# A change to a kernel

A Trainium2 kernel in Tile for eight cores. Each change is traced through the code before it is run; then its result is given, and at the end why.

## The inputs

From the reference program:

~~~python
D_MODEL = 1024
BATCH = 1
SEQ = 2048
DEPTH = 1
D_MIX = D_MODEL
GROUP_W = D_MIX // 4
HEAD_DIM = 64
SC_WIDTH = GROUP_W
SC_KERNEL = 3
CF_WIDTH = GROUP_W
CF_KERNEL = 31
POOL_WIDTH = GROUP_W
POOL_WINDOWS = (2, 4, 8, 16)
POOL_GROUPS = len(POOL_WINDOWS)
POOL_GW = POOL_WIDTH // POOL_GROUPS
NSA_HEADS = GROUP_W // HEAD_DIM
NSA_KV_DIM = HEAD_DIM
CMP_BLOCK = 32
CMP_STRIDE = 16
CMP_HIDDEN = 256
SLC_BLOCK = 64
SLC_TOPN = 16
WIN = 512
Q_BLOCK = 128
ROPE_THETA = 10000.0
N_EXPERTS = 16
N_GROUPS = 4
EXPERTS_PER_GROUP = N_EXPERTS // N_GROUPS
TOPK_GROUP = 1
TOP_K = 2
D_EXPERT = 512
MOE_BLOCK = 256
DN_ALPHA = (2 * DEPTH) ** 0.25
DN_BETA = (8 * DEPTH) ** -0.25
LN_EPS = 1e-5
NEG = -1e30
FORCE = 1e4
IN_WIDTH = sum(IN_SIZES)
kernel_name = "hymba_style_conv_pool_nsa_moe_deepnorm"
~~~

The reference program's inputs, by name, type and shape, before any split over the cores:

~~~text
x: bfloat16 [1, 2048, 1024]
w_in: bfloat16 [1, 1024, 2188]
conv_a_w: bfloat16 [1, 3, 256]
conv_b_w: bfloat16 [1, 31, 256]
conv_b_b: bfloat16 [1, 256]
cf_ln_g: bfloat16 [1, 256]
cf_ln_b: bfloat16 [1, 256]
pool_w: bfloat16 [1, 4, 64, 64]
pool_scale: bfloat16 [1, 256]
cmp_pe_k: bfloat16 [1, 32, 64]
cmp_pe_v: bfloat16 [1, 32, 64]
cmp_k_w1: bfloat16 [1, 2048, 256]
cmp_k_w2: bfloat16 [1, 256, 64]
cmp_v_w1: bfloat16 [1, 2048, 256]
cmp_v_w2: bfloat16 [1, 256, 64]
w_out: bfloat16 [1, 1024, 1024]
ln1_g: bfloat16 [1, 1024]
ln1_b: bfloat16 [1, 1024]
ln2_g: bfloat16 [1, 1024]
ln2_b: bfloat16 [1, 1024]
router_w: bfloat16 [1024, 16]
router_bias: bfloat16 [16]
moe_w_gate: bfloat16 [1, 16, 1024, 512]
moe_w_up: bfloat16 [1, 16, 1024, 512]
moe_w_down: bfloat16 [1, 16, 512, 1024]
~~~

## The kernel

This version passes the check below. Parts that the changes do not touch are left out, as marked.

~~~python
import numpy as np
import ml_dtypes
import concourse.bass as bass
import concourse.tile as tile
from concourse import mybir
BF = mybir.dt.bfloat16
F32 = mybir.dt.float32
I32 = mybir.dt.int32
F16 = mybir.dt.float16
ALU = mybir.AluOpType
ACTF = mybir.ActivationFunctionType
AX = mybir.AxisListType
GROUPS = [list(range(8))]
NEG = -1.0e30
ALPHA = 2.0 ** 0.25
EPS = 1e-5
USC = 1.0 / 64
NI = 6
BIG = float(2 ** 20)
CAP = 128.0 * NI
DBG = None
def input_shard_spec():
    return {}
def _tables():
# ... lines 25 to 37 left out
    iota = np.tile(ar(128)[None, :], (128, 1))
# ... lines 39 to 53 left out
    for c in range(8):
# ... lines 55 to 67 left out
        A = np.ones((128, 2, 32)); Bt = np.zeros((128, 2, 32)); bef = np.zeros((128, 2, 32))
# ... lines 69 to 98 left out
    per = np.concatenate([per, np.tile(iv[:, None, :], (1, 128, 1)).astype(np.float32)], 2)
# ... lines 100 to 112 left out
def kernel(tc, ins, outs):
    nc = tc.nc
    out = outs[0]
    V, S, G, T, Y = nc.vector, nc.scalar, nc.gpsimd, nc.tensor, nc.sync
# ... lines 117 to 123 left out
    x1all = nc.dram_tensor("x1all", [2048, 1024], BF)
    ysend = nc.dram_tensor("ysend", [2176, 1024], BF)
    yrecv = [nc.dram_tensor("yrecv%d" % j, [1024, 1024], BF) for j in range(2)]
    P = tc.sbuf_pool(name="pers", bufs=1)
    PS = tc.psum_pool(name="ps", bufs=1)
    with P as pp, PS as ps:
        def mm_t(name="mm"):
            return ps.tile([128, 512], F32, name=name, tag="mm", bufs=2)
        def at_t(name="at"):
            return ps.tile([128, 512], F32, name=name, tag="at", bufs=2)
        def tp_t(name="tp"):
            return ps.tile([128, 1024], BF, name=name, tag="tp", bufs=2)
        def pt(shape, dt, name):
            return pp.tile(shape, dt, name=name)
# ... lines 138 to 145 left out
        def pct(shape, dt, name):
            return pcp.tile(shape, dt, name=name)
        def p1t(shape, dt, name):
            return p1.tile(shape, dt, name=name)
        def p2t(shape, dt, name):
            return p2.tile(shape, dt, name=name)
        def wt(shape, dt, name, bufs=2):
            return wp.tile(shape, dt, name=name, bufs=bufs)
        def behind(op, other, why="order on the engine"):
            tc.add_manual_dep(op.ins, other.ins.name, mybir.DependencyInfo(mybir.DependencyClass.NoSync, mybir.DependencyReason.SCHED_ONLY), reason=why)
# ... lines 156 to 166 left out
        NPER = per.shape[2]
# ... lines 168 to 185 left out
        def cut(n):
            nonlocal o
            r = pr[:, o:o + n]
            o += n
            return r
# ... lines 191 to 205 left out
        def load_win(a, b):
            w_ = pct([128, 8, b - a], BF, "win%d" % a)
            last_win[0] = Y.dma_start(out=w_[:], in_=wsrc[:, :, a:b])
            chunks[(a, b)] = w_
        def win(k, a, b):
            for (lo, hi), w_ in chunks.items():
                if lo <= a and b <= hi:
                    return w_[:, k, a - lo:b - lo]
# ... lines 214 to 228 left out
        KA = p1t([128, 16, 128], BF, "KA")
        KW = p1t([128, 2, 5, 128], BF, "KW")
        KD = p1t([128, 2, 128], BF, "KD")
# ... lines 232 to 240 left out
        def late_loads():
            load_win(0, 768)
            ld = [Y.dma_start(out=wout[:], in_=ins["w_out"][0].rearrange("(k p) f -> p k f", p=128))]
            for i, nm in enumerate(("ln1_g", "ln1_b")):
                ld.append(Y.dma_start(out=lnv[:, i, :], in_=ins[nm][0].partition_broadcast(128)))
            ld.append(Y.dma_start(out=rw[:], in_=ins["router_w"][:, :].rearrange("(k p) e -> p k e", p=128)))
            ld.append(Y.dma_start(out=rb[:], in_=ins["router_bias"][:].partition_broadcast(128)))
            return ld + [last_win[0]]
# ... lines 249 to 260 left out
        V.tensor_scalar(out=xT[:, :, 0, 0:32], in0=th4[:, :, 0, :], scalar1=hmask, scalar2=None, op0=ALU.mult)
        V.tensor_copy(out=xT[:, :, 1, 0:32], in_=th4[:, :, 1, :])
# ... lines 263 to 266 left out
        V.tensor_copy(out=smT[:], in_=t[:, 0:136].rearrange("p (c k) -> p c k", c=2)[:, :, 0:67])
        peT = smT[:, 0, 35:67]
        pace = [None]
        def proj(ps_ap, lhs, halo):
            for k in range(8):
                mm = T.matmul(ps_ap, lhsT=lhs(k), rhs=(xT[:, k, :, :] if halo else xT[:, k, :, 32:160]), start=(k == 0), stop=(k == 7))
                if pace[0] is not None:
                    behind(mm, pace[0], "in step with the maxima")
        wks = pct([128, 8, 2, 64], BF, "wks")
        V.tensor_copy(out=wks[:], in_=chunks[(1792, 2188)][:, :, 128:384].rearrange("p k (a b) -> p k a b", b=128)[:, :, :, 0:64])
        mkv = p1t([128, 544], BF, "mkv")
        V.memset(mkv[:, 0:264], 0.0)
        mk = mkv[:, 0:264].rearrange("p (j t) -> p j t", t=132)[:, :, 0:128]
        pk = mm_t()
        proj(pk[:, 0:320], lambda k: win(k, 1792, 1920), True)
        kcT = pct([128, 2, 160], BF, "kcT")
        V.tensor_copy(out=kcT[:], in_=pk[:, 0:320].rearrange("p (j t) -> p j t", j=2))
# ... lines 284 to 291 left out
        V.tensor_tensor(out=t1[:], in0=ksw[:], in1=cosT, op=ALU.mult)
        V.tensor_tensor(out=t2[:], in0=pr2[:, 0:256], in1=sinT, op=ALU.mult)
        V.tensor_tensor(out=mk, in0=t1[:].rearrange("p (j t) -> p j t", j=2), in1=t2[:].rearrange("p (j t) -> p j t", j=2), op=ALU.add)
        gts = p1t([128, 2, 12], F32, "gts")
        mv = mkv[:, 264:528].rearrange("p (j f) -> p j f", j=2)
        for j in range(2):
            pv = mm_t()
# ... lines 299 to 303 left out
            S.activation(out=gts[:, j, :], in_=pv[:, 128:140], func=ACTF.Tanh, scale=0.5)
        V.memset(mkv[:, 264:528].rearrange("p (a b) -> p a b", b=66)[:, :, 64:66], 1.0)
        V.tensor_scalar(out=gts[:], in0=gts[:], scalar1=0.5, scalar2=0.5, op0=ALU.mult, op1=ALU.add)
        V.tensor_copy(out=KD[0:64], in_=mk[0:64])
        V.tensor_copy(out=KW[64:128, :, 4, :], in_=mk[64:128])
        blkT = pct([128, 32, 16], BF, "blkT")
        for j in range(2):
            for a in range(2):
                V.tensor_tensor(out=blkT[:, a * 16:(a + 1) * 16, j * 8:(j + 1) * 8],
                                in0=kcT[:, j, 16 + 16 * a:144 + 16 * a].rearrange("p (i b) -> p b i", b=16),
                                in1=peT[:, a * 16:(a + 1) * 16].unsqueeze(2).to_broadcast([128, 16, 8]), op=ALU.add)
        hidT = pct([128, 2, 2, 16], BF, "hidT")
        for kv in range(2):
# ... lines 317 to 325 left out
        for kv in range(2):
            for m in range(2):
                T.matmul(pc[kv * 64:kv * 64 + 64, 0:16], lhsT=cw2[:, kv, m, :], rhs=hidT[:, kv, m, :], start=(m == 0), stop=(m == 1))
        mkvw = V.tensor_scalar(out=mkv[:, 528:544], in0=pc[:, 0:16], scalar1=0.5, scalar2=None, op0=ALU.mult)
        dg = pct([128, 2, 34, 128], BF, "dg")
        def taps(ks, eng, after=None):
            for k in ks:
                for c in range(2):
                    sc2 = 1.0 if k < 3 else 0.5 / USC
                    tp = eng.tensor_scalar(out=dg[:, c, k, :], in0=ident, scalar1=smT[:, c, k:k + 1], scalar2=sc2, op0=ALU.mult, op1=ALU.mult)
                    if after is not None:
                        tc.add_manual_dep(tp.ins, after.ins.name, mybir.DependencyInfo(mybir.DependencyClass.Sync, mybir.DependencyReason.DATA), reason="behind the kv columns")
        akv = p1t([128, 8, 544], BF, "akv")
        with tc.collective(replica_groups=GROUPS, shared_outs=[akv[:]], sems=1) as cc:
            (recv,) = cc.sems
            inc = cc.remote_dma_broadcast_einops(akv[:], mkv[:], remote_sem=recv, repeat="R p f -> S p R f")
            for ld in late_loads():
                tc.add_manual_dep(ld.ins, cc.last_trigger.ins.name, mybir.DependencyInfo(mybir.DependencyClass.Sync, mybir.DependencyReason.DATA), reason="after the kv send")
# ... lines 344 to 348 left out
        QN = p1t([64, 2, 4, 128], BF, "QN")
        QS = p1t([128, 2, 4, 128], BF, "QS")
        QW = p1t([128, 2, 4, 128], BF, "QW")
# ... lines 352 to 354 left out
        for hp in range(2):
# ... lines 356 to 365 left out
            for hh in range(2):
# ... lines 367 to 370 left out
                S.copy(out=QN[:, :, h, :], in_=r3(qn[src, :]))
        yT = p1t([128, 10, 2, 128], BF, "yT")
        def w1t(shape, dt, name, bufs=2):
            return w1.tile(shape, dt, name=name, bufs=bufs)
        kcn = p1t([128, 128], BF, "kcn")
        V.tensor_copy(out=kcn[:, 0:64].rearrange("p (r i) -> p r i", i=8), in_=akv[:, :, 528:536])
# ... lines 377 to 381 left out
        V.tensor_copy(out=vcn[:], in_=t[:, 64:128])
        VW = p1t([128, 2, 4, 66], BF, "VW")
        avf = akv[:].rearrange("p r f -> p (r f)")
        def reg(eng, i, hi):
            return eng.value_load(ivt[0:1, i:i + 1], min_val=0, max_val=hi)
        KMAX = 7 * 544 + 132
# ... lines 388 to 397 left out
        VS = p1t([128, 15, 66], BF, "VS")
        for st in range(15):
            G.tensor_copy(out=VS[:, st, :], in_=avf[:, bass.ds(gs[st] + 264, 66)])
        jr = [reg(T, 15 + st, 1) for st in range(7)]
        ydT = yT
        att = {}
        u2 = pct([128, 2, 2, 160], F16, "u2")
# ... lines 405 to 413 left out
        def conv(j):
# ... lines 415 to 418 left out
            for c in range(2):
                for k in range(31):
                    tp = T.matmul(pb[:, c * 128:(c + 1) * 128], lhsT=u2[:, c, j, k + 2:k + 130], rhs=dg[:, c, 3 + k, :], start=False, stop=(c == 1 and k == 30), skip_group_check=True)
                    tc.add_manual_dep(tp.ins, pace[0].ins.name, mybir.DependencyInfo(mybir.DependencyClass.NoSync, mybir.DependencyReason.SCHED_ONLY), reason="in step with the maxima")
# ... lines 423 to 443 left out
            for a in range(4):
                T.transpose(t[:, a * 128:(a + 1) * 128], yb[:, a // 2, (a % 2) * 128:(a % 2) * 128 + 128], ident)
            V.tensor_copy(out=yT[:, 2:4, j, :], in_=t[:, 0:256].rearrange("p (c t) -> p c t", c=2))
            S.copy(out=yT[:, 8:10, j, :], in_=t[:, 256:512].rearrange("p (c t) -> p c t", c=2))
        dds = []
        def pooling():
# ... lines 450 to 473 left out
        def pool_mix():
            for c in range(2):
                dd = dds[c]
                py = mm_t()
                T.matmul(py[:, 0:256], lhsT=pw[:, c, :], rhs=dd[:].rearrange("p j t -> p (j t)"), start=True, stop=True)
                S.activation(out=yT[:, 4 + c].rearrange("p j t -> p (j t)"), in_=py[:, 0:256], func=ACTF.Copy, scale=smT[:, c, 34:35])
                yield
        def short_conv():
            for c in range(2):
# ... lines 483 to 498 left out
                for k in range(3):
                    T.matmul(pcv[:, 0:256], lhsT=dg[:, c, k, :], rhs=ua[:, :, 30 + k:158 + k], start=(k == 0), stop=(k == 2))
                V.tensor_tensor(out=yT[:, c].rearrange("p j t -> p (j t)"), in0=ab[:], in1=pcv[:, 0:256], op=ALU.mult)
                yield
        def fillers():
            yield from pooling()
            yield from conv(0)
            yield from pool_mix()
            yield from short_conv()
            yield from conv(1)
        filler = fillers()
        def fill(at):
            pace[0] = at
            next(filler, None)
        acc2 = ps.tile([128, 2, 512], F32, name="acc2", tag="acc2", bufs=1)
        def att_cmp(j):
            psc = acc2[:, j]
            T.matmul(psc, lhsT=ident, rhs=cmk[:, j, :].unsqueeze(1).to_broadcast([128, 4, 128]), start=True, stop=False, skip_group_check=True)
            for h in range(4):
                T.matmul(psc[:, h * 128:(h + 1) * 128], lhsT=QN[:, j, h, :], rhs=kcn[0:64, :], start=False, stop=(h == 3), skip_group_check=True)
# ... lines 519 to 561 left out
            V.tensor_tensor(out=fc[:], in0=rc[:], in1=g3[:, :, 0], op=ALU.mult)
            V.tensor_tensor(out=yd[:], in0=poc[:, 0:256].rearrange("p (h d) -> p h d", h=4), in1=fc[:].unsqueeze(2).to_broadcast([128, 4, 64]), op=ALU.mult)
            att[j] = (yd, g3, selb)
        MS = p1t([128, 4, 15, 2], F32, "MS")
        def qsel(st, rows):
            return QS[rows, 1] if st >= 7 else QS[rows, bass.ds(jr[st], 1)].rearrange("p o h t -> p (o h) t")
        def pass1(steps):
            for st in steps:
                pq = at_t()
                for h in range(4):
                    mmk = T.matmul(pq[:, h * 128:(h + 1) * 128], lhsT=qsel(st, slice(0, 128))[:, h, :], rhs=KA[:, st, :], start=True, stop=True)
                V.tensor_reduce(out=MS[:, :, st, :], in_=pq[:].rearrange("p (h b t) -> p h b t", h=4, t=64), axis=AX.X, op=ALU.max)
                fill(mmk)
        sel1 = p1t([128, 46], F32, "sel1")
        V.memset(sel1[:, 0:16], NEG)
        def att_max(j):
# ... lines 578 to 590 left out
            for w_ in range(2):
                pq = at_t()
                T.matmul(pq[:], lhsT=ident, rhs=tri.unsqueeze(1).to_broadcast([128, 4, 128]), start=True, stop=False, skip_group_check=True)
                for h in range(4):
                    if w_ == 0:
# ... lines 596 to 600 left out
            tmp = w1t([128, 4, 30], F32, "mtmp", 2)
            V.tensor_tensor(out=tmp[:, :, 0:2 * ns], in0=MS[:, :, 0:ns, :].rearrange("p h s b -> p h (s b)"), in1=selb[:, 0:2 * ns].unsqueeze(1).to_broadcast([128, 4, 2 * ns]), op=ALU.add)
            mx = w1t([128, 2, 4], F32, "mx", 2)
            V.tensor_reduce(out=mx[:, 0, :], in_=tmp[:, :, 0:2 * ns], axis=AX.X, op=ALU.max)
            tmpw = w1t([128, 4, 4], F32, "mtmpw", 2)
            V.tensor_tensor(out=tmpw[:], in0=Mw[:], in1=twv[:, j, :].unsqueeze(1).to_broadcast([128, 4, 4]), op=ALU.add)
            V.tensor_reduce(out=mx[:, 1, :], in_=tmpw[:], axis=AX.X, op=ALU.max)
            V.tensor_tensor(out=mx[:], in0=mx[:], in1=Md[:], op=ALU.max)
            V.tensor_scalar(out=mx[:], in0=mx[:], scalar1=-1.0, scalar2=None, op0=ALU.mult)
            AUG = w1t([128, 4, 128], BF, "AUG", 2)
            G.memset(AUG[:], 0.0)
            V.tensor_tensor(out=AUG[:, :, 0:4], in0=twv[:, j, :].unsqueeze(1).to_broadcast([128, 4, 4]), in1=mx[:, 1, :].unsqueeze(2).to_broadcast([128, 4, 4]), op=ALU.add)
            V.tensor_copy(out=AUG[:, :, 4], in_=mx[:, 1, :])
            V.tensor_tensor(out=AUG[:, :, 64:64 + 2 * ns], in0=selb[:, 0:2 * ns].unsqueeze(1).to_broadcast([128, 4, 2 * ns]), in1=mx[:, 0, :].unsqueeze(2).to_broadcast([128, 4, 2 * ns]), op=ALU.add)
            V.tensor_copy(out=AUG[:, :, 96], in_=mx[:, 0, :])
            t = tp_t()
# ... lines 617 to 620 left out
        def scores(lhs, rhs, mask, v, acc, first, last):
            pq = at_t()
            T.matmul(pq[:], lhsT=lhs, rhs=rhs, start=True, stop=mask is None, skip_group_check=True)
            if mask is not None:
                T.matmul(pq[:], lhsT=ident, rhs=mask.unsqueeze(1).to_broadcast([128, 4, 128]), start=False, stop=True, skip_group_check=True)
            pe = w1t([128, 512], BF, "pe", 4)
            S.activation(out=pe[:], in_=pq[:], func=ACTF.Exp)
            for h in range(4):
                T.matmul(acc[:, h * 65:(h + 1) * 65], lhsT=pe[:, h * 128:(h + 1) * 128], rhs=v,
                         start=(first and h == 0), stop=last, skip_group_check=True)
        def settle(j, acc, w_):
# ... lines 632 to 636 left out
            yt = w1t([128, 4, 64], F32, "yt")
            V.tensor_tensor(out=yt[:], in0=a3[:, :, 0:64], in1=rs[:].unsqueeze(2).to_broadcast([128, 4, 64]), op=ALU.mult)
            if w_ == 1:
                G.tensor_tensor(out=yd[:], in0=yd[:], in1=yt[:], op=ALU.add)
# ... lines 641 to 644 left out
            for c in range(2):
                T.transpose(t[:, c * 128:(c + 1) * 128], ydb[:, c * 128:(c + 1) * 128], ident)
            V.tensor_copy(out=yT[:, 6:8, j, :], in_=t[:, 0:256].rearrange("p (c t) -> p c t", c=2))
        def window(j):
            acc = mm_t()
            Q = QW[:, j].rearrange("p h t -> p (h t)")
            for b in range(5):
                scores(KW[:, j, b, :], Q, wtriT if b == 0 else triT if b == 4 else None,
                       VW[:, j, b, 0:65] if b < 4 else mv[:, j, 66:131], acc, b == 0, b == 4)
            settle(j, acc, 1)
        def own_block(j):
            scores(KD[:, j, :], QS[:, j].rearrange("p h t -> p (h t)"), triT, mv[:, j, 0:65], acc2[:, j], True, False)
        def blocks(steps):
            for st in steps:
                ac = acc2[:, 1] if st >= 7 else acc2[:, bass.ds(jr[st], 1)].rearrange("p o f -> p (o f)")
                scores(KA[:, st, :], qsel(st, slice(0, 128)).rearrange("p h t -> p (h t)"), None, VS[:, st, 0:65], ac, False, st in (6, 14))
# ... lines 661 to 674 left out
        def p_e(shape, dt, name):
            return pep.tile(shape, dt, name=name)
# ... lines 677 to 679 left out
        def load_expert(dst, w_, eid):
            res = []
            for t_, nm in zip(dst, ("moe_w_gate", "moe_w_up", "moe_w_down")):
                res.append(Y.dma_start(out=t_[:, w_], in_=ins[nm][0, bass.ds(eid, 1), :, :].rearrange("o (k p) f -> p (o k) f", p=128)))
            return res
        tab = pt([128, 16, 2], F32, "tab")
        G.tensor_copy(out=tab[:, :, 0], in_=iota16)
        G.tensor_copy(out=tab[:, :, 1], in_=ms[:, 16:17].to_broadcast([128, 16]))
        zt = pt([128, 512], BF, "zt")
        G.memset(zt[:], 0.0)
# ... lines 690 to 695 left out
        for b in range(2):
            loads.append(Y.dma_start(out=ysend[:, b * 512:(b + 1) * 512].rearrange("(a p) f -> p a f", p=128), in_=zt[:].unsqueeze(1).to_broadcast([128, 17, 512])))
        for ld in loads:
            tc.add_manual_dep(ld.ins, wkv.ins.name, mybir.DependencyInfo(mybir.DependencyClass.Sync, mybir.DependencyReason.DATA), reason="after kv gather")
        x1 = pt([128, 2, 1024], BF, "x1")
        gate = pt([128, 2, 16], F32, "gate")
        def layer_norm(z, gi, dst):
            st = wt([128, 2, 6], F32, "st")
# ... lines 704 to 716 left out
        V.tensor_scalar(out=rbh[:], in0=rb[:], scalar1=0.5, scalar2=None, op0=ALU.add)
        def mix(pz, j, ks, start, stop):
            for c in range(2):
                for i, k in enumerate(ks):
                    T.matmul(pz[c][:], lhsT=yT[:, k, j, :], rhs=wout[:, k if k < 8 else k - 6, c * 512:(c + 1) * 512],
                             start=(start and i == 0), stop=(stop and i == len(ks) - 1), skip_group_check=True)
        def outmix_a(j):
            pz = [mm_t() for c in range(2)]
            for a in range(2):
                for c in range(2):
                    T.matmul(pz[c][:], lhsT=(alh, all_)[a], rhs=xo[:, j, c * 512:(c + 1) * 512], start=(a == 0), stop=False, skip_group_check=True)
            mix(pz, j, (2, 3, 8, 9, 4, 5, 0, 1), False, False)
            return pz
        def outmix(j, pz):
            z = w1t([128, 1024], F32, "z", 1)
            x1l = w1t([128, 1024], BF, "x1l", 1)
            st = w1t([128, 2, 6], F32, "st")
            mix(pz, j, (6, 7), False, True)
            H = [slice(c * 512, (c + 1) * 512) for c in range(2)]
            for c in range(2):
                V.bn_stats(out=st[:, c, :], in_=pz[c][:])
            ag = w1t([128, 2], F32, "ag")
            V.bn_aggr(out=ag[:], in_=st[:])
            r = w1t([128, 2], F32, "lnr")
            V.tensor_scalar(out=r[:, 0:1], in0=ag[:, 1:2], scalar1=EPS, scalar2=None, op0=ALU.add)
            G.tensor_tensor(out=r[:, 0:1], in0=r[:, 0:1], in1=mhalf, op=ALU.pow)
            for c in range(2):
                V.scalar_tensor_tensor(out=z[:, H[c]], in0=pz[c][:], scalar=ag[:, 0:1], in1=lnv[:, 0, H[c]], op0=ALU.subtract, op1=ALU.mult)
            pl = pz[0]
            x1T = w1t([128, 2, 8, 128], BF, "x1T", 1)
            for c in range(2):
                V.scalar_tensor_tensor(out=z[:, H[c]], in0=z[:, H[c]], scalar=r[:, 0:1], in1=lnv[:, 1, H[c]], op0=ALU.mult, op1=ALU.add)
                S.copy(out=x1[:, j, H[c]], in_=z[:, H[c]])
                V.tensor_tensor(out=x1l[:, H[c]], in0=z[:, H[c]], in1=x1[:, j, H[c]], op=ALU.subtract)
                t = tp_t()
                for a, src in enumerate((x1[:, j, H[c]], x1l[:, H[c]])):
                    for k in range(4):
                        T.transpose(t[:, a * 512 + k * 128:a * 512 + (k + 1) * 128], src[:, k * 128:(k + 1) * 128], ident)
                    (V.tensor_copy if a else S.copy)(out=x1T[:, a, c * 4:c * 4 + 4].rearrange("p k t -> p (k t)"), in_=t[:, a * 512:(a + 1) * 512])
                    for k in range(4):
                        T.matmul(pl[:, 0:16], lhsT=x1T[:, a, c * 4 + k, :], rhs=rw[:, c * 4 + k, :], start=(k == 0 and a == 0 and c == 0), stop=(k == 3 and a == 1 and c == 1))
            th = w1t([128, 16], F32, "rth")
            S.activation(out=th[:], in_=pl[:, 0:16], func=ACTF.Tanh, scale=0.5)
            bi_ = w1t([128, 24], F32, "bia")
            V.scalar_tensor_tensor(out=bi_[:, 0:16], in0=th[:], scalar=0.5, in1=rbh[:], op0=ALU.mult, op1=ALU.add)
            aff = w1t([128, 16], F32, "aff")
            V.tensor_scalar(out=aff[:], in0=th[:], scalar1=0.5, scalar2=0.5, op0=ALU.mult, op1=ALU.add)
            b4 = bi_[:, 0:16].rearrange("p (g e) -> p g e", e=4)
            hi_ = w1t([128, 4, 2], F32, "hi_")
            lo_ = w1t([128, 4, 2], F32, "lo_")
            V.tensor_tensor(out=hi_[:], in0=b4[:, :, 0:4:2], in1=b4[:, :, 1:4:2], op=ALU.max)
            V.tensor_tensor(out=lo_[:], in0=b4[:, :, 0:4:2], in1=b4[:, :, 1:4:2], op=ALU.add)
            gs = w1t([128, 16], F32, "gs")
            g8 = w1t([128, 8], F32, "g8")
            V.memset(gs[:, 4:16], -3.0e30)
            V.tensor_tensor(out=gs[:, 0:4], in0=hi_[:, :, 0], in1=hi_[:, :, 1], op=ALU.add)
            V.tensor_tensor(out=lo_[:, :, 0], in0=lo_[:, :, 0], in1=lo_[:, :, 1], op=ALU.max)
            V.memset(g8[:, 1:8], -3.0e30)
            V.tensor_tensor(out=gs[:, 0:4], in0=gs[:, 0:4], in1=lo_[:, :, 0], op=ALU.max)
            V.memset(bi_[:, 16:24], -3.0e30)
            V.tensor_reduce(out=g8[:, 0:1], in_=gs[:, 0:4], axis=AX.X, op=ALU.max)
            V.match_replace(out=gs[:], in_to_replace=g8[:], in_values=gs[:], imm_value=-2.0e38)
            V.tensor_scalar(out=gs[:, 0:4], in0=gs[:, 0:4], scalar1=-2.0e38, scalar2=-1.0e30, op0=ALU.not_equal, op1=ALU.mult)
            V.tensor_tensor(out=b4, in0=b4, in1=gs[:, 0:4].unsqueeze(2).to_broadcast([128, 4, 4]), op=ALU.add)
            e8 = w1t([128, 8], F32, "e8")
            V.max(out=e8[:], in_=bi_[:])
            V.memset(e8[:, 2:8], -3.0e30)
            bj = w1t([128, 24], F32, "bj")
            V.match_replace(out=bj[:], in_to_replace=e8[:], in_values=bi_[:], imm_value=-2.0e38)
            wsum = w1t([128, 1], F32, "wsum")
            V.scalar_tensor_tensor(out=aff[:], in0=bj[:, 0:16], scalar=-2.0e38, in1=aff[:], op0=ALU.is_equal, op1=ALU.mult, accum_out=wsum[:])
            V.reciprocal(out=wsum[:], in_=wsum[:])
            V.tensor_scalar(out=gate[:, j, :], in0=aff[:], scalar1=wsum[:], scalar2=None, op0=ALU.mult)
        agate = pt([128, 2, 8, 16], F32, "agate")
        def exchange(j):
            with tc.collective(replica_groups=GROUPS, shared_outs=[agate[:, j], x1all[j * 1024:(j + 1) * 1024, :]], sems=2) as cc:
                r0, r1 = cc.sems
                dst = x1all[j * 1024:(j + 1) * 1024, :]
                i1 = cc.remote_dma_broadcast_einops(dst.rearrange("(R p) f -> p R f", R=8), x1[:, j, :], remote_sem=r1, repeat="R p f -> S p R f")
                i0 = cc.remote_dma_broadcast_einops(agate[:, j], gate[:, j, :], remote_sem=r0, repeat="R p e -> S p R e")
                cc.wait_inc(r0, i0, acquire=[agate[:, j]])
                cc.wait_inc(r1, i1, acquire=[dst])
        window(0)
        window(1)
        own_block(0)
        own_block(1)
        blocks(range(7))
        settle(0, acc2[:, 0], 0)
        mixed = outmix_a(0)
        outmix(0, mixed)
        exchange(0)
        blocks(range(7, 15))
        settle(1, acc2[:, 1], 0)
        mixed = outmix_a(1)
        outmix(1, mixed)
        exchange(1)
        if DBG:
            DBG("yT", yT[:]); DBG("mkv", mkv[:]); DBG("x1", x1[:]); DBG("gate", gate[:])
        w1_cm.__exit__(None, None, None)
        p1_cm.__exit__(None, None, None)
        p2_cm = tc.sbuf_pool(name="ph2", bufs=1, side="right", reuse_waits="tile")
        p2 = p2_cm.__enter__()
        wp_cm = tc.sbuf_pool(name="work2", bufs=2, side="right", reuse_waits="tile")
        wp = wp_cm.__enter__()
        agp = agate[:].rearrange("p j r e -> p (j r) e").rearrange("p t e -> p e t")
        mem = p2t([128, 16, 16], BF, "mem")
        V.tensor_scalar(out=mem[:], in0=agp, scalar1=0.0, scalar2=None, op0=ALU.is_gt)
        memb = p2t([128, 16, 16], BF, "memb")
        V.tensor_scalar(out=memb[:], in0=agp, scalar1=0.0, scalar2=BIG, op0=ALU.is_gt, op1=ALU.mult)
        on16 = p2t([128, 256], F32, "on16")
        V.memset(on16[:], 1.0)
        pm_ = mm_t()
        memf = mem[:].rearrange("p e t -> p (e t)")
        T.matmul(pm_[:, 256:512], lhsT=ones, rhs=memf, start=True, stop=True)
        T.matmul(pm_[:, 0:256], lhsT=ustr, rhs=memf, start=True, stop=False)
        T.matmul(pm_[:, 0:256], lhsT=ident, rhs=memb[:].rearrange("p e t -> p (e t)"), start=False, stop=True)
        cum = p2t([128, 16, 16], F32, "cum")
        V.tensor_tensor_scan(out=cum[:].rearrange("p e t -> p (e t)"), data0=on16[:], data1=pm_[:, 256:512], initial=0.0, op0=ALU.mult, op1=ALU.add)
        se = p2t([128, 17], F32, "se")
        V.memset(se[:, 0:1], 0.0)
        V.tensor_copy(out=se[:, 1:17], in_=cum[:, :, 15])
        nti = p2t([128, 16], I32, "nti")
        V.scalar_tensor_tensor(out=nti[:], in0=se[:, 1:17], scalar=127.0, in1=se[:, 0:16], op0=ALU.add, op1=ALU.subtract)
        V.tensor_scalar(out=nti[:], in0=nti[:], scalar1=-128, scalar2=None, op0=ALU.bitwise_and)
        ntf = p2t([128, 8, 2], F32, "ntf")
        V.tensor_copy(out=ntf[:].rearrange("p c e -> p (c e)"), in_=nti[:])
        base = p2t([128, 8, 2], F32, "base")
        V.memset(base[:], 0.0)
        V.tensor_copy(out=base[:, :, 1], in_=ntf[:, :, 0])
        st8 = p2t([128, 5, 8], F32, "st8")
        keep, spc, sic, nte, fst = [st8[:, i, :] for i in range(5)]
        own = p2t([128, 8], F32, "own")
        exc = p2t([128, 8], F32, "exc")
        spare = p2t([128, 8], F32, "spare")
        xic = p2t([128, 8], F32, "xic")
        V.tensor_copy(out=nte, in_=ntf[:, :, 0])
        V.tensor_tensor(out=own[:], in0=ntf[:, :, 0], in1=ntf[:, :, 1], op=ALU.add)
        V.tensor_scalar(out=keep, in0=own[:], scalar1=CAP, scalar2=None, op0=ALU.min)
        V.tensor_scalar(out=fst, in0=keep, scalar1=256.0, scalar2=None, op0=ALU.max)
        V.tensor_tensor(out=exc[:], in0=own[:], in1=keep, op=ALU.subtract)
        V.tensor_scalar(out=spare[:], in0=fst, scalar1=-1.0, scalar2=CAP, op0=ALU.mult, op1=ALU.add)
        V.tensor_tensor_scan(out=xic[:], data0=on16[:, 0:8], data1=exc[:], initial=0.0, op0=ALU.mult, op1=ALU.add)
        V.tensor_tensor_scan(out=sic, data0=on16[:, 0:8], data1=spare[:], initial=0.0, op0=ALU.mult, op1=ALU.add)
        V.tensor_tensor(out=spc, in0=sic, in1=spare[:], op=ALU.subtract)
        xs = p2t([128, 8], F32, "xs")
        V.tensor_tensor(out=xs[:], in0=xic[:], in1=exc[:], op=ALU.subtract)
        me = p2t([128, 5, 1], F32, "me")
        V.tensor_copy(out=me[:], in_=st8[:, :, bass.ds(vpid, 1)])
        kp_, sp_, si_, ne_, fs_ = [me[:, i, :] for i in range(5)]
        Qa = p2t([128, 16, 16], F32, "Qa")
        R = p2t([128, 16, 16], F32, "R")
        fl = lambda ap: ap.rearrange("p e t -> p (e t)")
        bc = lambda ap: ap.unsqueeze(2).to_broadcast([128, 16, 16])
        V.tensor_tensor(out=fl(Qa[:]), in0=pm_[:, 0:256], in1=fl(cum[:]), op=ALU.add)
        bs = p2t([128, 16], F32, "bs")
        V.tensor_tensor(out=bs[:], in0=base[:].rearrange("p c e -> p (c e)"), in1=se[:, 0:16], op=ALU.subtract)
        km1 = p2t([128, 1], F32, "km1")
        V.scalar_tensor_tensor(out=km1[:], in0=fs_, scalar=1.0, in1=sp_, op0=ALU.add, op1=ALU.subtract)
        xs2 = xs[:].unsqueeze(2).to_broadcast([128, 8, 2])
        rk = p2t([128, 8, 2], F32, "rk")
        V.tensor_scalar(out=rk[:], in0=xs2, scalar1=km1[:], scalar2=-CAP - BIG, op0=ALU.add, op1=ALU.add)
        rkf = rk[:].rearrange("p c e -> p (c e)")
        V.tensor_tensor(out=rkf, in0=rkf, in1=bs[:], op=ALU.add)
        lob = p2t([128, 8, 2], F32, "lob")
        V.tensor_scalar(out=lob[:], in0=xs2, scalar1=sp_, scalar2=km1[:], op0=ALU.max, op1=ALU.add)
        code = p2t([128, 16, 16], F32, "code")
        V.tensor_tensor(out=R[:], in0=Qa[:], in1=bc(rkf), op=ALU.add)
        V.tensor_tensor(out=code[:], in0=R[:], in1=bc(lob[:].rearrange("p c e -> p (c e)")), op=ALU.is_ge)
        V.tensor_tensor(out=code[:], in0=code[:], in1=R[:], op=ALU.mult)
        qw = p2t([128, 2, 16], F32, "qw")
        bw = p2t([128, 2], F32, "bw")
        V.tensor_scalar(out=bw[:], in0=bs[:, bass.ds(vpid * 2, 2)], scalar1=1.0 - BIG, scalar2=None, op0=ALU.add)
        V.tensor_tensor(out=qw[:], in0=Qa[:, bass.ds(vpid * 2, 2), :], in1=bw[:].unsqueeze(2).to_broadcast([128, 2, 16]), op=ALU.add)
        V.scalar_tensor_tensor(out=qw[:], in0=qw[:], scalar=CAP, in1=qw[:], op0=ALU.is_le, op1=ALU.mult)
        cw_ = code[:, bass.ds(vpid * 2, 2), :]
        V.scalar_tensor_tensor(out=cw_, in0=qw[:], scalar=0.0, in1=cw_, op0=ALU.max, op1=ALU.add)
        cd = p2t([128, 2, 16], F32, "cd")
        ct = code[:].rearrange("p e t -> p t e")
        V.tensor_reduce(out=cd[:, 0, :], in_=ct, axis=AX.X, op=ALU.max)
        V.tensor_reduce(out=cd[:, 1, :], in_=ct, axis=AX.X, op=ALU.add)
        V.tensor_tensor(out=cd[:, 1, :], in0=cd[:, 1, :], in1=cd[:, 0, :], op=ALU.subtract)
        ci = p2t([128, 2, 32], I32, "ci")
        V.tensor_scalar(out=ci[:, 0, :], in0=cd[:].rearrange("p k t -> p (k t)"), scalar1=-1.0, scalar2=None, op0=ALU.add)
        V.tensor_scalar(out=ci[:, 1, :], in0=ci[:, 0, :], scalar1=7, scalar2=None, op0=ALU.logical_shift_right)
        V.tensor_scalar(out=ci[:, 0, :], in0=ci[:, 0, :], scalar1=127, scalar2=None, op0=ALU.bitwise_and)
        cf = p2t([128, 2, 32], F32, "cf")
        V.tensor_copy(out=cf[:], in_=ci[:])
        eq = p2t([128, 32, NI], BF, "eq")
        V.tensor_tensor(out=eq[:], in0=cf[:, 1, :].unsqueeze(2).to_broadcast([128, 32, NI]), in1=iota16[:, 0:NI].unsqueeze(1).to_broadcast([128, 32, NI]), op=ALU.is_equal)
        eq4 = eq[:].rearrange("p (k t) n -> p k t n", k=2)
        cfb = p2t([128, 32], BF, "cfb")
        V.tensor_copy(out=cfb[:], in_=cf[:, 0, :])
        Rm = p2t([128, 2, 16, 2, NI], BF, "Rm")
        for k in range(2):
            V.tensor_tensor(out=Rm[:, k], in0=eq4[:, k].unsqueeze(2).to_broadcast([128, 16, 2, NI]), in1=tab[:].unsqueeze(3).to_broadcast([128, 16, 2, NI]), op=ALU.mult)
        oh = [(wt([128, 1024], BF, "yy", 2) if tb < 2 else p2t([128, 1024], BF, "oh%d" % tb))[:].rearrange("p (a b) -> p a b", b=128) for tb in range(4)]
        def onehot(tb, lo, hi):
            return V.tensor_tensor(out=oh[tb][:, lo:hi, :], in0=iota.unsqueeze(1).to_broadcast([128, hi - lo, 128]), in1=cfb[:, tb * 8 + lo:tb * 8 + hi].unsqueeze(2).to_broadcast([128, hi - lo, 128]), op=ALU.is_equal)
        onehot(0, 0, 8)
        for t8 in range(6):
            G.tensor_scalar(out=oh[2][:, t8, :], in0=iota, scalar1=cf[:, 0, 16 + t8:17 + t8], scalar2=None, op0=ALU.is_equal)
        for t8 in range(1, 8):
            S.activation(out=oh[3][:, t8, :], in_=iota, func=ACTF.Abs, bias=cf[:, 0, 24 + t8:25 + t8], scale=-1.0)
        S.activation(out=oh[3][:, 1:8, :], in_=oh[3][:, 1:8, :], func=ACTF.Relu, bias=on16[:, 0:1], scale=-1.0)
        onehot(1, 0, 8)
        onehot(2, 6, 8)
        ohl = onehot(3, 0, 1)
        def place(dst, rhs):
            for te in range(32):
                T.matmul(dst, lhsT=oh[te // 8][:, te % 8, :], rhs=rhs(te), start=(te == 0), stop=(te == 31))
        pL = at_t()
        place(pL[:, 0:2 * NI], lambda te: Rm[:, te // 16, te % 16].rearrange("p v n -> p (v n)"))
        L = p2t([128, 3, NI + 1], F32, "L")
        V.tensor_copy(out=L[:, 0:2, 0:NI], in_=pL[:, 0:2 * NI].rearrange("p (v n) -> p v n", v=2))
        idi = p2t([128, 3, NI + 1], I32, "idi")
        idg = p2t([128, NI], I32, "idg")
        V.scalar_tensor_tensor(out=idg[:], in0=L[:, 0, 0:NI], scalar=128.0, in1=L[:, 1, 0:NI], op0=ALU.mult, op1=ALU.add)
        last = [None]
        def gather(ig, name="xg", bufs=6):
            xg = wt([128, 1024], BF, name, bufs)
            last[0] = G.indirect_dma_start(out=xg[:], out_offset=None, in_=x1all[:, :], in_offset=bass.IndirectOffsetOnAxis(ap=ig, axis=0))
            return xg
        xgs = [gather(idg[:, i:i + 1]) for i in range(NI)]
        ee = p2t([128, 8, 2], F32, "ee")
        eef = ee[:].rearrange("p c e -> p (c e)")
        V.tensor_tensor(out=ee[:], in0=base[:], in1=ntf[:], op=ALU.add)
        V.tensor_scalar(out=eef, in0=eef, scalar1=-CAP, scalar2=0.0, op0=ALU.add, op1=ALU.max)
        V.tensor_tensor(out=ee[:], in0=ee[:], in1=xs[:].unsqueeze(2).to_broadcast([128, 8, 2]), op=ALU.add)
        ctf = p2t([128, 16], F32, "ctf")
        lo_ = p2t([128, 16], F32, "le_")
        tmp16 = p2t([128, 16], F32, "tmp16")
        rr = p2t([128, 2], F32, "rr")
        for a in range(2):
            thr = sp_ if a == 0 else rr[:, 0:1]
            V.tensor_scalar(out=lo_[:], in0=eef, scalar1=thr, scalar2=None, op0=ALU.is_le)
            V.tensor_reduce(out=ctf[:, 6 + a:7 + a], in_=lo_[:], axis=AX.X, op=ALU.add)
            V.scalar_tensor_tensor(out=tmp16[:], in0=lo_[:], scalar=1.0e9, in1=eef, op0=ALU.mult, op1=ALU.add)
            V.tensor_reduce(out=rr[:, a:a + 1], in_=tmp16[:], axis=AX.X, op=ALU.min)
        V.tensor_scalar(out=ctf[:, 6:8], in0=ctf[:, 6:8], scalar1=15.0, scalar2=None, op0=ALU.min)
        rI = p2t([128, 6], F32, "rI")
        V.tensor_scalar(out=rI[:], in0=i128, scalar1=sp_, scalar2=fs_, op0=ALU.add, op1=ALU.subtract)
        isf = p2t([128, 6], F32, "isf")
        sb_ = p2t([128, 6], F32, "sb_")
        V.tensor_scalar(out=isf[:], in0=i128, scalar1=fs_, scalar2=None, op0=ALU.is_ge)
        V.tensor_scalar(out=ctf[:, 0:6], in0=i128, scalar1=ne_, scalar2=None, op0=ALU.is_ge)
        V.tensor_scalar(out=sb_[:], in0=rI[:], scalar1=rr[:, 0:1], scalar2=2.0, op0=ALU.is_ge, op1=ALU.add)
        V.tensor_tensor(out=sb_[:], in0=sb_[:], in1=ctf[:, 0:6], op=ALU.subtract)
        V.tensor_tensor(out=sb_[:], in0=sb_[:], in1=isf[:], op=ALU.mult)
        V.tensor_tensor(out=ctf[:, 0:6], in0=ctf[:, 0:6], in1=sb_[:], op=ALU.add)
        ctl = p2t([1, 8], I32, "ctl")
        V.tensor_copy(out=ctl[:], in_=ctf[0:1, 0:8])
        ex0 = Y.value_load(ctl[0:1, 6:7], min_val=0, max_val=15)
        for ld in load_expert((wg, wu, wd), 2, ex0):
            tc.add_manual_dep(ld.ins, last[0].ins.name, mybir.DependencyInfo(mybir.DependencyClass.Sync, mybir.DependencyReason.DATA), reason="after the gathers")
        gt = p2t([128, 2, 16], F32, "gt")
        gv = p2t([128, 16, 16], F32, "gv")
        eqg = p2t([128, 16, 16], F32, "eqg")
        behind(V.scalar_tensor_tensor(out=gv[:], in0=code[:], scalar=0.0, in1=agp, op0=ALU.is_gt, op1=ALU.mult), ohl, "gates behind the lists")
        behind(V.tensor_tensor(out=eqg[:], in0=code[:], in1=cd[:, 0, :].unsqueeze(1).to_broadcast([128, 16, 16]), op=ALU.is_equal), ohl, "gates behind the lists")
        V.tensor_tensor(out=eqg[:], in0=eqg[:], in1=gv[:], op=ALU.mult)
        V.tensor_reduce(out=gt[:, 1, :], in_=gv[:].rearrange("p e t -> p t e"), axis=AX.X, op=ALU.add)
        V.tensor_reduce(out=gt[:, 0, :], in_=eqg[:].rearrange("p e t -> p t e"), axis=AX.X, op=ALU.add)
        V.tensor_tensor(out=gt[:, 1, :], in0=gt[:, 1, :], in1=gt[:, 0, :], op=ALU.subtract)
        Rg = p2t([128, 32, NI], BF, "Rg")
        V.tensor_tensor(out=Rg[:], in0=eq[:], in1=gt[:].rearrange("p k t -> p (k t)").unsqueeze(2).to_broadcast([128, 32, NI]), op=ALU.mult)
        pG = at_t()
        place(pG[:, 0:NI], lambda te: Rg[:, te, :])
        V.tensor_copy(out=L[:, 2, 0:NI], in_=pG[:, 0:NI])
        bad = p2t([128, NI], F32, "bad")
        V.scalar_tensor_tensor(out=bad[:], in0=rI[:], scalar=rr[:, 1:2], in1=isf[:], op0=ALU.is_ge, op1=ALU.mult)
        gs_ = p2t([128, NI], F32, "gs_")
        V.tensor_scalar(out=gs_[:], in0=bad[:], scalar1=-1.0, scalar2=1.0, op0=ALU.mult, op1=ALU.add)
        V.tensor_tensor(out=gs_[:], in0=gs_[:], in1=L[:, 2, 0:NI], op=ALU.mult)
        idf = p2t([128, 3, NI], F32, "idf")
        inv_ = p2t([128, 2, NI], F32, "inv_")
        V.scalar_tensor_tensor(out=idf[:, 0, :], in0=L[:, 0, 0:NI], scalar=128.0, in1=L[:, 1, 0:NI], op0=ALU.mult, op1=ALU.add)
        V.tensor_scalar(out=inv_[:, 0, :], in0=gs_[:], scalar1=0.0, scalar2=ms[:, 17:18], op0=ALU.is_le, op1=ALU.mult)
        V.tensor_scalar(out=inv_[:, 1, :], in0=L[:, 2, 0:NI], scalar1=0.0, scalar2=ms[:, 17:18], op0=ALU.is_le, op1=ALU.mult)
        V.tensor_tensor(out=idf[:, 1:3, :], in0=inv_[:], in1=idf[:, 0:1, :].to_broadcast([128, 2, NI]), op=ALU.add)
        V.tensor_copy(out=idi[:, :, 0:NI], in_=idf[:])
        def item(xg, isc, gcol, ev, nw):
            t = tp_t()
            for k in range(8):
                T.transpose(t[:, k * 128:(k + 1) * 128], xg[:, k * 128:(k + 1) * 128], ident)
            xgT = wt([128, 8, 128], BF, "xgT")
            V.tensor_copy(out=xgT[:].rearrange("p k t -> p (k t)"), in_=t[:])
            yield
            wgv, wuv, wdv = [w[:, 0:nw][:, bass.ds(ev, 1)] for w in (wg, wu, wd)]
            pg = mm_t()
            for k in range(8):
                T.matmul(pg[:], lhsT=xgT[:, k, :], rhs=wgv[:, 0, k, :], start=(k == 0), stop=(k == 7))
            sg = wt([128, 512], F32, "sg")
            S.activation(out=sg[:], in_=pg[:], func=ACTF.Silu)
            yield
            pu = mm_t()
            for k in range(8):
                T.matmul(pu[:], lhsT=xgT[:, k, :], rhs=wuv[:, 0, k, :], start=(k == 0), stop=(k == 7))
            hh = wt([128, 512], BF, "hh", 1)
            V.tensor_tensor(out=hh[:], in0=pu[:], in1=sg[:], op=ALU.mult)
            yield
            t = tp_t()
            for k in range(4):
                T.transpose(t[:, k * 128:(k + 1) * 128], hh[:, k * 128:(k + 1) * 128], ident)
            hT = wt([128, 512], BF, "hT")
            S.copy(out=hT[:], in_=t[:, 0:512])
            yield
            yy = wt([128, 1024], BF, "yy", 2)
            for c in range(2):
                py = at_t()
                for k in range(4):
                    T.matmul(py[:], lhsT=hT[:, k * 128:(k + 1) * 128], rhs=wdv[:, 0, k, c * 512:(c + 1) * 512], start=(k == 0), stop=(k == 3))
                if c:
                    V.tensor_scalar(out=yy[:, c * 512:(c + 1) * 512], in0=py[:], scalar1=gcol, scalar2=None, op0=ALU.mult)
                else:
                    S.activation(out=yy[:, c * 512:(c + 1) * 512], in_=py[:], func=ACTF.Copy, scale=gcol)
            G.indirect_dma_start(out=ysend[:, :], out_offset=bass.IndirectOffsetOnAxis(ap=isc, axis=0), in_=yy[:], in_offset=None, compute_op=ALU.add)
        ex1 = Y.value_load(ctl[0:1, 7:8], min_val=0, max_val=15)
        for ld in load_expert((wg, wu, wd), 3, ex1):
            tc.add_manual_dep(ld.ins, last[0].ins.name, mybir.DependencyInfo(mybir.DependencyClass.Sync, mybir.DependencyReason.DATA), reason="after the gathers")
        its = []
        for i in range(NI):
            nw = 2 if i < 2 else 3 if i == 2 else 4
            ev = T.value_load(ctl[0:1, i:i + 1], min_val=0, max_val=nw - 1)
            its.append(item(xgs[i], idi[:, 1, i:i + 1], gs_[:, i:i + 1], ev, nw))
        none = iter(())
        for n in (0, 1, 0, 0):
            next(its[n])
        for i in range(NI):
            nxt = its[i + 1] if i + 1 < NI else none
            next(nxt, None)
            next(its[i])
            next(its[i + 2] if i + 2 < NI else none, None)
            next(nxt, None)
            next(its[i], None)
        QO = p2t([128, 16, 2], F32, "QO")
        RO = p2t([128, 16, 2], F32, "RO")
        MO = p2t([128, 16, 2], F32, "MO")
        for j in range(2):
            for d_, s_ in ((QO, Qa), (RO, R), (MO, mem)):
                V.tensor_copy(out=d_[:, :, j:j + 1], in_=s_[:, :, bass.ds(vpid + 8 * j, 1)])
        V.tensor_tensor(out=QO[:], in0=QO[:], in1=bs[:].unsqueeze(2).to_broadcast([128, 16, 2]), op=ALU.add)
        sik = p2t([128, 8], F32, "sik")
        V.tensor_scalar(out=sik[:], in0=sic, scalar1=km1[:], scalar2=None, op0=ALU.add)
        c8 = p2t([128, 16, 2, 8], F32, "c8")
        for j in range(2):
            V.tensor_tensor(out=c8[:, :, j, :], in0=sik[:].unsqueeze(1).to_broadcast([128, 16, 8]), in1=RO[:, :, j].unsqueeze(2).to_broadcast([128, 16, 8]), op=ALU.is_le)
        cO = p2t([128, 16, 2], F32, "cO")
        V.tensor_reduce(out=cO[:], in_=c8[:], axis=AX.X, op=ALU.add)
        e2b = e2c.unsqueeze(2).to_broadcast([128, 16, 2])
        V.tensor_tensor(out=cO[:], in0=cO[:], in1=e2b, op=ALU.subtract)
        V.scalar_tensor_tensor(out=cO[:], in0=QO[:], scalar=CAP + BIG, in1=cO[:], op0=ALU.is_ge, op1=ALU.mult)
        V.tensor_tensor(out=cO[:], in0=cO[:], in1=e2b, op=ALU.add)
        cX = p2t([128, 2, 16, 2], F32, "cX")
        V.tensor_scalar(out=cX[:, 0], in0=cO[:], scalar1=-1.0, scalar2=7.0, op0=ALU.mult, op1=ALU.add)
        V.tensor_tensor(out=cX[:, 0], in0=cX[:, 0], in1=MO[:], op=ALU.mult)
        V.tensor_tensor(out=cX[:, 1], in0=cO[:], in1=MO[:], op=ALU.mult)
        rif = p2t([128, 2, 2], F32, "rif")
        V.tensor_reduce(out=rif[:], in_=cX[:].rearrange("p a e j -> p a j e"), axis=AX.X, op=ALU.max)
        V.tensor_scalar(out=rif[:, 0, :], in0=rif[:, 0, :], scalar1=-1.0, scalar2=7.0, op0=ALU.mult, op1=ALU.add)
        notsame = p2t([128, 2], F32, "notsame")
        V.tensor_tensor(out=notsame[:], in0=rif[:, 0, :], in1=rif[:, 1, :], op=ALU.not_equal)
        V.tensor_scalar(out=rif[:], in0=rif[:], scalar1=128.0, scalar2=ms[:, 16:17], op0=ALU.mult, op1=ALU.add)
        ridx = p2t([128, 2, 2], I32, "ridx")
        V.tensor_copy(out=ridx[:], in_=rif[:])
        tot = p2t([128, 4], F32, "tot")
        V.tensor_tensor(out=tot[:, 0:1], in0=si_, in1=xic[:, 7:8], op=ALU.min)
        cmpb = p2t([128, NI], F32, "cmpb")
        V.scalar_tensor_tensor(out=cmpb[:], in0=rI[:], scalar=tot[:, 0:1], in1=bad[:], op0=ALU.is_lt, op1=ALU.mult)
        V.tensor_reduce(out=tot[:, 1:2], in_=cmpb[:], axis=AX.X, op=ALU.add)
        V.tensor_reduce(out=tot[:, 2:3], in_=bad[:], axis=AX.X, op=ALU.add)
        V.tensor_scalar(out=tot[:, 2:3], in0=tot[:, 2:3], scalar1=-1.0, scalar2=float(NI), op0=ALU.mult, op1=ALU.add)
        V.tensor_tensor(out=tot[:, 3:4], in0=tot[:, 2:3], in1=tot[:, 1:2], op=ALU.add)
        ec6 = p2t([128, NI, 16], F32, "ec6")
        V.tensor_tensor(out=ec6[:], in0=eef.unsqueeze(1).to_broadcast([128, NI, 16]), in1=rI[:].unsqueeze(2).to_broadcast([128, NI, 16]), op=ALU.is_le)
        eF = p2t([128, NI], F32, "eF")
        V.tensor_reduce(out=eF[:], in_=ec6[:], axis=AX.X, op=ALU.add)
        V.tensor_scalar(out=eF[:], in0=eF[:], scalar1=15.0, scalar2=None, op0=ALU.min)
        ctl2 = p2t([1, 10], I32, "ctl2")
        V.tensor_copy(out=ctl2[:, 0:6], in_=eF[0:1, :])
        V.tensor_copy(out=ctl2[:, 6:10], in_=tot[0:1, :])
# ... lines 1097 to 1113 left out
        of = out[0].rearrange("(b p) d -> p b d", p=128)
# ... lines 1115 to 1117 left out
        H = [slice(c * 512, (c + 1) * 512) for c in range(2)]
        pz2 = []
        for j in range(2):
            V.tensor_scalar(out=dgn[:, j, :], in0=ident, scalar1=notsame[:, j:j + 1], scalar2=None, op0=ALU.mult)
            pz2.append([(at_t if j else mm_t)() for c in range(2)])
            for c in range(2):
                for a in range(2):
                    T.matmul(pz2[j][c][:], lhsT=(alh, all_)[a], rhs=x1[:, j, H[c]], start=(a == 0), stop=False, skip_group_check=True)
        with tc.collective(replica_groups=GROUPS, shared_outs=[yrecv[0][:, :], yrecv[1][:, :], every[:]], sems=4) as cc:
            sm4 = cc.sems
            def a2a(j):
                return cc.remote_dma_broadcast_einops(yrecv[j][:, :].rearrange("(R p) f -> p R f", R=8),
                                                      ysend[j * 1024:(j + 1) * 1024, :].rearrange("(S p) f -> p S f", S=8),
                                                      remote_sem=sm4[j], rearrange="R p S f -> S p R f")
            def fetch(j):
                ys = []
                for a in range(2):
                    yy = wt([128, 1024], BF, "xg", 6)
                    G.indirect_dma_start(out=yy[:], out_offset=None, in_=yrecv[j][:, :], in_offset=bass.IndirectOffsetOnAxis(ap=ridx[:, a, j:j + 1], axis=0))
                    ys.append(yy)
                return ys
# ... lines 1139 to 1158 left out
            def send(j):
                return cc.remote_dma_broadcast_einops(every[:, j], om[:, j], remote_sem=sm4[2 + j], repeat="R p f -> S p R f")
# ... lines 1161 to 1182 left out
~~~

## The check

Each version is built for the chip and then run in the instruction-level simulator with its race detector on. The run must end, and the outputs must be finite and agree with the reference within bounds. A version can fail by a data race, a semaphore race, a deadlock, NaN or inf, wrong values, a read of memory that it has not written, or a refusal by the build. The simulator fills memory that was never written with NaN and refuses most reads of bytes that still belong to an earlier tile. Tile gives a tile its slot at its first write; tiles of one tag take their slots in the order in which the code first writes them, while other ready work may be reordered; a deadlock over slots is found when the kernel is built.

## Change 1, to the kernel above

~~~diff
--- before.py
+++ after.py
@@ -983,7 +983,7 @@
         place(pG[:, 0:NI], lambda te: Rg[:, te, :])
         V.tensor_copy(out=L[:, 2, 0:NI], in_=pG[:, 0:NI])
         bad = p2t([128, NI], F32, "bad")
-        V.scalar_tensor_tensor(out=bad[:], in0=rI[:], scalar=rr[:, 1:2], in1=isf[:], op0=ALU.is_ge, op1=ALU.mult)
+        V.scalar_tensor_tensor(out=bad[:], in0=rI[:], scalar=sp_, in1=isf[:], op0=ALU.is_ge, op1=ALU.mult)
         gs_ = p2t([128, NI], F32, "gs_")
         V.tensor_scalar(out=gs_[:], in0=bad[:], scalar1=-1.0, scalar2=1.0, op0=ALU.mult, op1=ALU.add)
         V.tensor_tensor(out=gs_[:], in0=gs_[:], in1=L[:, 2, 0:NI], op=ALU.mult)
~~~

### Trace

1. The diff has one hunk. In `V.scalar_tensor_tensor(out=bad[:], ...)` the scalar operand changes from `rr[:, 1:2]` to `sp_`. It touches `bad` [128, 6] F32, `rI`, `isf`, and column 1 of `me`. No PSUM bank, semaphore, pool tag, shape or DMA is edited.

2. Is the operand legal and written? `sp_` is `me[:, 1, :]`, a [128, 1] F32 SBUF slice. It is filled by `V.tensor_copy(out=me[:], in_=st8[:, :, bass.ds(vpid, 1)])`, well before this line. Row 1 of `st8` is `spc`, written by `V.tensor_tensor(out=spc, in0=sic, in1=spare[:], ...)`. The Trainium skill describes a pointer scalar as a [P, 1] operand read per partition, and all inputs start at partition 0. The operand is legal and initialised.

3. Does a lost reader break anything? `rr[:, 1:2]` is still written by the second trip of `for a in range(2)`, now with no printed reader. `rr[:, 0:1]` still feeds `thr` and `sb_`. An unread write leaves no wait unmet; Tile derives the dependency of `bad` on `me` from the access.

4. What does `bad` become? `rI = i128 + sp_ - fs_` and `isf = (i128 >= fs_)`. Where `isf` is 1, `rI >= sp_` holds. All values are small multiples of 128 and exact in fp32. Hence `bad == isf`. Before, only borrowed items from a third expert onward were bad; now every borrowed item is. With `fs_ = 256` the vector goes from at most the last two items (each earlier expert takes at least one) to `0 0 1 1 1 1`. With `fs_ = 768` it stays all 0.

5. Are borrowed items then lost? `gs_ = (1 - bad) * L[:, 2]` becomes 0, so the regular `item` path adds zeros for them. Yet `bad` also feeds `cmpb = (rI < tot0) * bad`, its count `tot1`, `tot2 = 6 - sum(bad)` and `tot3 = tot2 + tot1`. These reach `ctl2` together with `eF`, the expert per item. Index row `idi[:, 2]` is built from the unmasked `L[:, 2]`. This is the data for a second path over items `tot2 .. tot3 - 1`.

6. Is that range still well formed? `bad` is a suffix of the six items because `i128` ascends. `rI` ascends with it, so `cmpb` is a prefix of that suffix. First trip at `fs_ = 256`: item 2, `rI = sp_`; middle: item 3, `sp_ + 128`; last: item 5, `sp_ + 384`. With 256 rows of work, `tot2 = 2`, `tot1 = 2`, `tot3 = 4`: items 2 and 3. The expert for each is the count of `eef <= rI`, valid for the first and second borrowed expert as well as a third. The consumer in lines 1097 to 1113 is left out, including any bounds on its loads.

7. With no excess, is there a change? `exc` is 0, `xic[:, 7]` is 0, so `tot0 = 0`; `rI >= 0` where `bad` is 1, so `tot1 = 0`. Those items already have gate 0, and the result is identical.

8. Are scatter rows in bounds? `idi[:, 1] = idf + (gs_ <= 0) * ms[:, 17:18]`. For an empty row, `idf` is 0 and the target should be the spare rows 2048 to 2175 of `ysend`. For a filled borrowed row now marked bad, `idf` is a real token. If column 17 is about 2048, token 500 goes to row 2548 or higher, past 2175. Column 17 comes from the left-out `_tables`, and the scatter names no printed bound. This remains open, and applies only to cores that receive borrowed work. It already concerned third-expert rows before the change.

9. Static loads are unaffected: `ctf[:, 0:6]` selects weights with `sb_`, which does not use `bad`. `ev` therefore keeps its range up to `nw - 1`, and `ex0`, `ex1` still load. No slot order changes. Zero gates multiply finite results in `py`, so no NaN arises there.

10. Weighing: the edit routes all borrowed items to the remainder path, whose count and start derive from `bad`, its row index from `L` and its expert from `eef` and `rI`. The riskiest access is the scatter through `idi[:, 1]` in step 8, not closed by a printed line when borrowed rows exist; an out-of-bounds access would come first. Next is an unseen bound in the remainder loop. For the values, `cmpb` and `tot3` close the main suspicion that work is dropped. The forecast is a pass, with moderate confidence.

Verdict before the run: it passes the check (chance of passing: 62 in 100).

### Result

The version read memory that it had not written, or went out of bounds.

~~~text
concourse.bass_interp.WorkerFailure: Worker process crashed during simulation: 1 (exit code 1), 2 (exit code 1)
Worker 1 raised ValueError: Out of bounds access - some indices were bigger than the bounds check: 2175. The first is 3062 as a uint32, in I-2803.
(The other workers' errors are in this exception's `raised`, and on stderr.)
~~~

## Trying a fix

Step 8 names it: 2175 is the last row of `ysend`, and 3062 in worker 1 fits `idf` plus a likely `ms[:, 17:18]` of 2048 or more. A repair can send each masked row to its spare row; a minimum with that column does so for both index rows.

~~~diff
--- before.py
+++ after.py
@@ -994,4 +994,5 @@
         V.tensor_scalar(out=inv_[:, 1, :], in0=L[:, 2, 0:NI], scalar1=0.0, scalar2=ms[:, 17:18], op0=ALU.is_le, op1=ALU.mult)
         V.tensor_tensor(out=idf[:, 1:3, :], in0=inv_[:], in1=idf[:, 0:1, :].to_broadcast([128, 2, NI]), op=ALU.add)
+        V.tensor_scalar(out=idf[:, 1:3, :], in0=idf[:, 1:3, :], scalar1=ms[:, 17:18], scalar2=None, op0=ALU.min)
         V.tensor_copy(out=idi[:, :, 0:NI], in_=idf[:])
         def item(xg, isc, gcol, ev, nw):
~~~

Real tokens are at most 2047, so the minimum leaves live rows alone if column 17 starts at 2048, and it turns token plus spare row into the spare row alone. No tile or semaphore is added. The risk is the left-out remainder path, which now runs for first and second borrowed experts: a bound on `tot[:, 2:3]` assuming at least 4, or on its count, may fail next. That holds the chance to moderate. Chance of passing: 66 in 100.

The patched version passed the check.

The run confirms that the minimum keeps the scatter within `ysend` and that the borrowed rows, now left to the remainder path, still give values within bounds; it was not run on a chip. The value of `ms[:, 17:18]` is set in left-out lines; here it is inferred from the shape of `ysend` and from the reported index. The patch cures the fault and gives up no part of the change. Its half on row 2 was not tested alone, and by the printed code it is not needed: there the offset is added only where the unmasked gate in `L[:, 2]` is 0, which is an empty row whose `idf` is 0.

## Why change 1 failed

The rule that decides the case is that, under a bounds check that stops the run as here, an indirect scatter's index must stay within its tensor whatever value is scattered; it comes from the bounds check that stopped the run. Under such a check a row of zeros still needs a legal destination.

Before the change, `rr[:, 1:2]` limited `bad` to items at or past the end of the second borrowed expert. That such items held no token whose row plus the offset left `ysend` in that run is inferred from its pass.

Chip: not run; the bad index itself is real.

The trace in hindsight. Step 8 found the exact place and even computed "row 2548 or higher, past 2175", then wrote "This remains open"; step 10 still forecast a pass. It left the value of column 17 to `_tables`. The printed shapes make it likely: `ysend` has 17 blocks of 128 zeroed rows, so 2048 to 2175 are the only rows no token owns, and an offset of 2048 or more added to any token above 127 leaves the tensor. Step 8 also noted that third-expert rows already had this weakness, but did not weigh that the change widens the masked set to every borrowed row, so the earlier pass gave no cover.

Step 5 is incomplete: "the regular `item` path adds zeros for them" assumes a legal destination. The zero gate does not cancel the index. The deciding counts of steps 4 and 6 hold, with `i128` taken as 0 to 640 in steps of 128, which no printed line shows. The trace's other worry, an unseen bound in the remainder loop, did not appear: the patched version leaves that loop alone and passes.

To carry over. When a change widens a mask that zeroes a gate, follow the same mask into the scatter index: under such a bounds check, an "invalid" offset that is added to the row, rather than put in its place, and that no later minimum limits as in the patch, is safe only if the sum stays within the spare rows for every masked row, as it does where the row already holds 0.
